# A change to a kernel

A Trainium2 kernel in raw Bass. Each change is traced through the code before it is run; then its result is given, and at the end why.

## The inputs

From the reference program:

~~~python
D_MODEL = 1024
BATCH = 1
SEQ = 256
DEPTH = 2
HEAD_DIM = 64
N_MIX_HEADS = D_MODEL // HEAD_DIM
A_Q_HEADS = N_MIX_HEADS // 2
A_KV_HEADS = 2
B_Q_HEADS = N_MIX_HEADS - A_Q_HEADS
B_KV_HEADS = 2
MIX_WIDTH = (A_Q_HEADS + B_Q_HEADS) * HEAD_DIM
QA_W = A_Q_HEADS * HEAD_DIM
KVA_W = A_KV_HEADS * HEAD_DIM
QB_W = B_Q_HEADS * HEAD_DIM
KVB_W = B_KV_HEADS * HEAD_DIM
IN_WIDTH = QA_W + 2 * KVA_W + QB_W + 2 * KVB_W
SPLITS = [QA_W, QA_W + KVA_W, QA_W + 2 * KVA_W, QA_W + 2 * KVA_W + QB_W,
          QA_W + 2 * KVA_W + QB_W + KVB_W]
BLOCK = 128
WINDOW = 128
GRID_W = 64
ROPE_THETA = 10000.0
ROPE_FREQS = HEAD_DIM // 4
PEER_HEADS = 8
PEER_NKEYS = 128
PEER_EXPERTS = PEER_NKEYS * PEER_NKEYS
PEER_DKEY = 256
PEER_TOPK = 16
PEER_CHUNK = 128
DEEPNORM_ALPHA = (2.0 * DEPTH) ** 0.25
DEEPNORM_BETA = (8.0 * DEPTH) ** -0.25
LN_EPS = 1e-5
RMS_EPS = 1e-6
NEG_INF = -1e30
DEPTH_2 = 1
MEM_LEN = 256
CONV_WIDTH = D_MODEL // 2
CONV_K = 3
ATT_HEADS = 8
KV_GROUPS = 2
def setup_inputs(seed=0):
    out = dict(first_inputs(seed))
    for name, value in second_inputs(seed + 1).items():
        if name != "x":
            out[name + "_2"] = value
    return out
def setup_inputs(seed=0):
    import zlib
    import numpy as np
    out = dict(_drawn_inputs(seed))
    spreads = {}
    factors = {'qn_g': 8.0,
     'kn_g': 7.188,
     'sink': 8.0,
     'gn_a_g': 3.714,
     'gn_b_g': 5.013,
     'pe_kc_2': 7.963}
    for name, (base, spread) in spreads.items():
        noise = np.random.default_rng([zlib.crc32(name.encode()), seed]).standard_normal(out[name].shape)
        drawn = base * np.exp(spread * noise) if base else spread * noise
        out[name] = __import__('jax').numpy.asarray(drawn.astype(out[name].dtype))
    for name, factor in factors.items():
        out[name] = (out[name] * factor).astype(out[name].dtype)
    return out
~~~

## The kernel

This version passes the check below. Parts that the changes do not touch are left out, as marked.

~~~python
import math
import numpy as np
import concourse.bass as bass
from concourse import mybir
from contextlib import ExitStack
P = 128
D = 1024
S = 256
DEPTH = 2
KB = D // P
TT = S // P
HD = 64
CW = 256
# ... lines 14 to 16 left out
QW = CHUNK // 4
# ... lines 18 to 23 left out
N_CONV, N_PROJ2 = 6, 6
# ... lines 25 to 36 left out
def build(nc, A, out):
    F32, U32, I32, F32R = mybir.dt.float32, mybir.dt.uint32, mybir.dt.int32, mybir.dt.float32r
    ALU, ACT, AX = mybir.AluOpType, mybir.ActivationFunctionType, mybir.AxisListType
    MUL, ADD, SUB, MAX = ALU.mult, ALU.add, ALU.subtract, ALU.max
    ctx = ExitStack()
    with ctx:
        def sb(name, shape, dt=F32):
            return ctx.enter_context(nc.sbuf_tensor(name, shape, dt))
        def sem(name):
            return ctx.enter_context(nc.semaphore(name))
# ... lines 47 to 60 left out
        wh = sb("wh", [P, 4, QW], F32R)
        wl = sb("wl", [P, 4, QW], F32R)
        xh = sb("xh", [P, KB, S], F32R)
        xl = sb("xl", [P, KB, S], F32R)
        gains0 = sb("gains0", [P, 2, D])
        gains1 = region(4352, 2, D)
        gains2 = region(10240, 1, D)
# ... lines 68 to 111 left out
        PS = ctx.enter_context(nc.psum_tensor("PS", [P, 8, 512], F32))
# ... lines 113 to 117 left out
        parts_ready = [sem(f"parts_ready{q}") for q in range(4)]
        parts_free = [sem(f"parts_free{q}") for q in range(4)]
# ... lines 120 to 124 left out
        src_ready = sem("src_ready")
# ... lines 126 to 130 left out
        gain_in = [sem(f"gain_in{s}") for s in range(4)]
        gain_free = [sem(f"gain_free{s}") for s in (0, 1)]
        consts_in = [sem(f"consts_in{i}") for i in range(24)]
# ... lines 134 to 137 left out
        arena_free = sem("arena_free")
# ... lines 139 to 167 left out
        ang_ready, trig_ready = sem("ang_ready"), sem("trig_ready")
# ... lines 169 to 171 left out
        pcT_ready, cmp_exp = sem("pcT_ready"), sem("cmp_exp")
        var2_ready, std2_ready = sem("var2_ready"), sem("std2_ready")
        silu_done, act_used = sem("silu_done"), sem("act_used")
        out_ready, out_done = sem("out_ready"), sem("out_done")
# ... lines 176 to 181 stand in the diff
        qkr = region(3072, TT, 640)
        tmp1 = region(28672, TT, D)
        tmp2 = region(30720, TT, D)
# ... lines 185 to 209 left out
        rope2 = region(12948, 2, 3, HD)
        angs = region(13332, 8, 96)
        pos_f = region(14100, 3)
        invf = region(14103, 32)
# ... lines 214 to 227 left out
        posv = region(16290, 3)
# ... lines 229 to 252 left out
        def _(sp):
            def stream(src, n):
                with sp.Fori(0, n // 2) as i:
                    for s in (0, 1):
                        sp.wait_ge(chunk_free[s], 2)
                        sp.sem_inc(chunk_free[s], -2)
                        sp.dma_start(ring[:, s, :], src(2 * i + s)).then_inc(chunk_in[s], 16)
            def load(src, s):
                sp.wait_ge(chunk_free[s], 2)
                sp.sem_inc(chunk_free[s], -2)
                sp.dma_start(ring[:, s, :], src).then_inc(chunk_in[s], 16)
            def gain(at, *rows, block2=False):
                sp.wait_ge(gain_free[at], 1)
                sp.sem_inc(gain_free[at], -1)
                dst = (gains0, gains1, gains2)[at + block2 * at]
                for i, g in enumerate(rows):
                    sp.dma_start(dst[:, i, 0:g.shape[-1]],
                                 g.partition_broadcast(P)).then_inc(gain_in[2 * at + i], 16)
# ... lines 271 to 273 left out
            for l in range(DEPTH):
                for s in (0, 1):
                    load(A["w_in"][l, s], s)
                sp.wait_ge(arena_free, 1)
                sp.sem_inc(arena_free, -1)
                sp.dma_start(memr[:, :, :], A["mem_2"][0].rearrange("(t p) d -> p t d", p=P)).then_inc(mem_in, 16)
                sp.dma_start(gainm[:, :], A["norm_mem_2"].partition_broadcast(P)).then_inc(memgain_in, 16)
# ... lines 281 to 342 left out
                with sp.Fori(0, N_BACK) as i:
# ... lines 344 to 347 left out
                for s in (0, 1):
                    load_v(NPAIR - 4 + s, s)
                gain(1, A["ln2_g"][l], A["ln2_b"][l])
# ... lines 351 to 357 stand in the diff
                    (peT[:, :, :], A["pe_2"]), (convw[:, :, :], A["conv_2"]),
                    (w2k[:, :, :, :], A["w2_2"]), (invf[:, :], A["c_invf"].partition_broadcast(P)))):
                sp.dma_start(dst, src).then_inc(consts_in[i], 16)
            sp.dma_start(pos_f[:, :].bitcast(I32), A["pos_2"]).then_inc(consts_in[8], 16)
            stream(lambda c: A["w_in_2"][2 + c], N_CONV + N_PROJ2 - 2)
            gain(0, A["norm_attn_out_2"])
            stream(lambda c: A["w1_2"][c], 8)
            gain(1, A["norm_mix_post_2"], block2=True)
# ... lines 366 to 390 left out
        def _(pool):
            def own(ins):
                ins.then_inc(pool_own, 1)
                pool.wait_ge(pool_own, 1)
                pool.sem_inc(pool_own, -1)
# ... lines 396 to 408 left out
            def power(n, at=0):
                pool.wait_ge(var_ready, 1)
                pool.sem_inc(var_ready, -1)
                pool.tensor_tensor(rstd[:, at:at + n], ve[:, at:at + n], mhalf[:, :].to_broadcast([P, n]),
                                   ALU.pow).then_inc(rstd_ready, 1)
            power(TT)
            def low(s, q, parts=3):
                pool.wait_ge(high_ready[q], 1)
                pool.sem_inc(high_ready[q], -1)
                part = pool.tensor_tensor(wl[:, q, :], ring[:, s, q * QW:(q + 1) * QW],
                                          wh[:, q, :].bitcast(F32), SUB)
                if q < parts - 1:
                    part.then_inc(parts_ready[q], 1)
                else:
                    own(part)
                    pool.sem_inc(parts_ready[q], 1)
                    pool.sem_inc(chunk_free[s], parts - 2)
            def chunk(s, parts=3):
                for q in range(parts):
                    low(s, q, parts)
# ... lines 429 to 437 left out
            for l in range(DEPTH):
# ... lines 439 to 449 left out
                for q in (0, 1):
                    pool.wait_ge(high_ready[q], 1)
                    pool.sem_inc(high_ready[q], -1)
                    pool.tensor_tensor(wl[:, q, :], ring[:, 0, q * QW:(q + 1) * QW],
                                       wh[:, q, :].bitcast(F32), SUB).then_inc(parts_ready[0] if q == 0 else pool_own, 1)
                pool.wait_ge(pool_own, 1)
                pool.sem_inc(pool_own, -1)
                pool.sem_inc(parts_ready[1], 1)
# ... lines 458 to 477 left out
                def kv_lows(s, q0):
                    for q in (q0, q0 + 1):
# ... lines 480 to 483 left out
                        if q < 3:
                            part.then_inc(parts_ready[q], 1)
                        else:
                            own(part)
                            pool.sem_inc(parts_ready[3], 1)
# ... lines 489 to 494 left out
                power(16)
                kv_lows(0, 2)
                power(4, 16)
                kv_lows(1, 0)
                power(4, 24)
# ... lines 500 to 507 stand in the diff
                    low(0, q, 4)
                power(TT)
                low(0, 3, 4)
                low_rest(N_WQ, 4)
                pool.sem_inc(pool_lows_done, 1)
                with pool.Fori(0, N_ROUTE // 2):
                    for s in (0, 1):
                        for q in (0, 2):
                            pool.wait_ge(high_ready[q], 1)
                            pool.sem_inc(high_ready[q], -1)
                            pool.tensor_tensor(wl[:, q, :], ring[:, s, q * QW:(q + 1) * QW],
                                               wh[:, q, :].bitcast(F32), SUB).then_inc(
# ... lines 520 to 522 left out
                        pool.sem_inc(parts_ready[2], 1)
# ... lines 524 to 548 left out
        def _(pe):
# ... lines 550 to 559 left out
            def to_xT(src):
                for t in range(TT):
                    pe.wait_ge(src_ready, 1)
                    pe.sem_inc(src_ready, -1)
                    transposes(2 + t, act_full, [(ps2(2 + t)[:, k * P:(k + 1) * P], src[:, t, k * P:(k + 1) * P])
                                                 for k in range(KB)])
            def xh_in(t):
                pe.wait_ge(xh_ready[t], 1)
                pe.sem_inc(xh_ready[t], -1)
# ... lines 569 to 613 stand in the diff
            def chunks(n, first, f, full):
                first(full)
                f(1, full)
                with pe.Fori(0, n // 2 - 1):
                    for s in (0, 1):
                        f(s, full)
            def rows_by_chunk(s, full, width=CW):
                pe.wait_ge(slot_free[s], 1)
                pe.sem_inc(slot_free[s], -1)
                for q in range(4):
                    pe.wait_ge(parts_ready[q], 1)
                    pe.sem_inc(parts_ready[q], -1)
# ... lines 626 to 631 left out
                    if q < 3:
                        last.then_inc(parts_free[q], 1)
                last.then_inc(full[s], 1)
            def chunk_by_cols(s, full):
                pe.wait_ge(slot_free[s], 1)
                pe.sem_inc(slot_free[s], -1)
                for q in range(4):
                    pe.wait_ge(parts_ready[q], 1)
                    pe.sem_inc(parts_ready[q], -1)
# ... lines 641 to 646 left out
                    if q < 3:
                        last.then_inc(parts_free[q], 1)
# ... lines 649 to 653 left out
            def weigh(begin=False, end=False):
                for j in range(2):
                    pe.wait_ge(wst_ready[j], 1)
                    pe.sem_inc(wst_ready[j], -1)
                    for c in range(2):
                        q = 2 * j + c
                        pe.wait_ge(parts_ready[q], 1)
                        pe.sem_inc(parts_ready[q], -1)
# ... lines 662 to 666 left out
                        if c == 0:
                            last.then_inc(parts_free[q], 1)
# ... lines 669 to 716 left out
            for l in range(DEPTH):
# ... lines 718 to 722 left out
                def turn_mem():
                    for t in range(TT):
                        pe.wait_ge(src_ready, 1)
                        pe.sem_inc(src_ready, -1)
# ... lines 727 to 729 left out
                pe.wait_ge(src_ready, 1)
                pe.sem_inc(src_ready, -1)
# ... lines 732 to 746 left out
                def kv_quarter(i):
# ... lines 748 to 755 left out
                    pe.wait_ge(parts_ready[q], 1)
                    pe.sem_inc(parts_ready[q], -1)
                    for b in range(2):
                        for k in range(2):
                            for j, (w, x) in enumerate(((wh, xh), (wh, xl), (wl, xh))):
                                cols = w[:, q, k * CW:(k + 1) * CW]
                                rows = x[:, 2 * q + k, :]
                                if l == 0:
                                    cols, rows = rows, cols
# ... lines 765 to 823 left out
                pe.wait_ge(src_ready, 1)
                pe.sem_inc(src_ready, -1)
# ... lines 826 to 846 left out
            pe.wait_ge(src_ready, 1)
            pe.sem_inc(src_ready, -1)
# ... lines 849 to 868 left out
            pe.wait_ge(src_ready, 1)
            pe.sem_inc(src_ready, -1)
# ... lines 871 to 893 left out
            pe.wait_ge(src_ready, 1)
            pe.sem_inc(src_ready, -1)
# ... lines 896 to 915 left out
            pe.wait_ge(src_ready, 1)
            pe.sem_inc(src_ready, -1)
# ... lines 918 to 930 left out
            for t in range(TT):
                pe.wait_ge(src_ready, 1)
                pe.sem_inc(src_ready, -1)
# ... lines 934 to 960 left out
        def _(act):
            def high(s, q):
                if q == 0:
                    act.wait_ge(chunk_in[s], 16)
                    act.sem_inc(chunk_in[s], -16)
# ... lines 966 to 972 stand in the diff
                    between()
                def chunk(c, s, later=True):
                    for q in range(3):
                        high(s, q)
                    if result:
                        result(c - 1, 1 - s)
# ... lines 979 to 987 stand in the diff
                        chunk(2 * i + 2, 0)
                if n % 2 == 0:
                    chunk(n - 1, 1)
                if result:
                    result(n - 1, (n - 1) % 2)
                if following:
                    for q in range(4):
                        high(n % 2, q)
                if late:
                    late(n - 2, n % 2)
                    late(n - 1, 1 - n % 2)
            def evac(s, dst, src, parts=None):
                act.wait_ge(act_full[s], 1)
                act.sem_inc(act_full[s], -1)
                if parts is not None:
                    act.sem_inc(parts_free[3], 1)
                act.activation(dst, src, ACT.Copy).then_inc(slot_free[s], 1)
# ... lines 1005 to 1011 left out
            def squares(src):
                act.wait_ge(sq_src, 1)
                act.sem_inc(sq_src, -1)
                act.activation(tmp2[:, 0, :], src, ACT.Square, accum_out=mv[:, 0, 0:1]).then_inc(sq_done, 1)
            def squares_to_xT():
                squares(h[:, 0, :])
                to_xT()
            def halves(s):
                return PS[:, 2 * s:2 * s + 2, 0:CW]
            def attention(units, scale, sink=lambda u: False, turned=None, beside=None):
                def exps(u):
# ... lines 1023 to 1025 left out
                    for r in range(4):
                        src = shf[:, u % 2, r, :] if raw is None else ps2(u % 2)[:, r * S:(r + 1) * S]
# ... lines 1028 to 1042 left out
                for u in range(units):
                    half = turned and u + 1 == units // 2
# ... lines 1045 to 1058 left out
            act.dma_start(qkg[:, :, :], A["qk_g"].partition_broadcast(P)).then_inc(consts_in[20], 16)
            act.dma_start(sinks[:, :, :], A["sink"].partition_broadcast(P)).then_inc(consts_in[21], 16)
            for q in range(4):
                act.sem_inc(parts_free[q], 1)
            act.sem_inc(kv_free, 1)
            for l in range(DEPTH):
# ... lines 1065 to 1075 left out
                def kv_done(u):
                    c = u // 2
                    if u % 2:
                        act.wait_ge(kv_full, 1)
                        act.sem_inc(kv_full, -1)
                        act.sem_inc(parts_free[3], 1)
# ... lines 1082 to 1112 left out
                def expert(c, s, j, first=False, kept=False):
                    act.wait_ge(act_full[j], 1)
                    act.sem_inc(act_full[j], -1)
                    act.sem_inc(parts_free[2 * j + 1], 1)
# ... lines 1117 to 1170 left out
                def cast(buf, j, first=False):
                    act.wait_ge(gated_ready[j], 1)
                    act.sem_inc(gated_ready[j], -1)
                    if not first:
                        act.wait_ge(wst_used[j], 1)
                        act.sem_inc(wst_used[j], -1)
                        act.sem_inc(parts_free[2 * j + 1], 1)
# ... lines 1178 to 1187 left out
                with act.Fori(0, N_BACK + 1):
                    for k in range(4):
                        weights(k % 2, back[k])
                for k in range(2):
                    weights(k, back[k])
                for j in range(2):
# ... lines 1194 to 1201 stand in the diff
                act.activation(angs[:, 7, :], angs[:, 3, :], ACT.Sin).then_inc(trig_ready, 1)
            def raw_out():
# ... lines 1204 to 1210 stand in the diff
            act.activation(gate[:, :, :], gate[:, :, :], ACT.Exp, scale=-1.0).then_inc(gate_exp, 1)
            for kv in range(2):
                act.wait_ge(act_full[kv], 1)
                act.sem_inc(act_full[kv], -1)
                act.sem_inc(chunk_free[1], 2)
                act.activation(hid[0:2 * NCMP, kv, :], PS[0:2 * NCMP, 2 * kv, 0:CW],
# ... lines 1217 to 1238 left out
            def silu(c, s):
                act.wait_ge(act_full[s], 1)
                act.sem_inc(act_full[s], -1)
                act.sem_inc(parts_free[3], 1)
# ... lines 1243 to 1255 left out
        def _(dve):
            def own(ins):
                ins.then_inc(dve_own, 1)
                dve.wait_ge(dve_own, 1)
                dve.sem_inc(dve_own, -1)
            def bc(ap, *shape):
                return ap.to_broadcast([P, *shape])
            def power(n, scale, eps, sums):
                dve.tensor_scalar(ve[:, 0:n], sums, scale, eps, MUL, ADD).then_inc(var_ready, 1)
                dve.wait_ge(rstd_ready, 1)
                dve.sem_inc(rstd_ready, -1)
            def layer_norm(src, dst, at, taken=None, to=src_ready):
# ... lines 1268 to 1275 left out
                dve.tensor_scalar(ve[:, 0:TT], mv[:, :, 1], 1.0, 1e-5, MUL, ADD).then_inc(var_ready, 1)
                for i in range(2):
                    dve.wait_ge(gain_in[2 * at + i], 16)
                    dve.sem_inc(gain_in[2 * at + i], -16)
                g = (gains0, gains1)[at]
                for t in range(TT):
                    own(dve.scalar_tensor_tensor(tmp2[:, t, :], src[:, t, :], mv[:, t, 0:1], g[:, 0, :], SUB, MUL))
                    if t == 0:
                        dve.wait_ge(rstd_ready, 1)
                        dve.sem_inc(rstd_ready, -1)
                    part = dve.scalar_tensor_tensor(dst[:, t, :], tmp2[:, t, :], rstd[:, t:t + 1], g[:, 1, :], MUL, ADD)
# ... lines 1287 to 1293 stand in the diff
                                             scale=1.0, scalar=0.0, op0=MUL, op1=ADD, accum_out=mv[:, t, 0:1])
                own(dve.engine_nop())
                power(TT, 1.0 / width, 1e-6, mv[:, :, 0])
                dve.wait_ge(gain_in[2 * at], 16)
                dve.sem_inc(gain_in[2 * at], -16)
                for t in range(TT):
                    part = dve.scalar_tensor_tensor(dst[:, t, 0:width], src[:, t, 0:width], rstd[:, t:t + 1],
                                                    (gains0, gains2)[at][:, 0, 0:width], MUL, MUL)
                    if ready:
                        part.then_inc(src_ready, 1)
                own(dve.engine_nop())
                dve.sem_inc(gain_free[at], 1)
            def sum_of_squares(src, t, to):
                dve.tensor_tensor_reduce(out=tmp2[:, t, 0:src.shape[-1]], in0=src, in1=src, scale=1.0, scalar=0.0,
                                         op0=MUL, op1=ADD, accum_out=to)
            def ask_power(sums):
                dve.tensor_scalar(ve[:, 0:TT], sums, 1.0 / D, 1e-6, MUL, ADD).then_inc(var_ready, 1)
# ... lines 1311 to 1319 stand in the diff
                for c in range(4):
                    s, cols = c % 2, slice(CW * c, CW * (c + 1))
                    if c:
                        low(s, 3)
                    take_rows(s)
                    own(dve.tensor_copy(o_all[:, :, cols], PS[:, 2 * s:2 * s + 2, 0:CW]))
# ... lines 1326 to 1332 left out
                    dve.tensor_tensor(o_all[:, :, cols], o_all[:, :, cols],
                                      bc(g[:, cols].unsqueeze(1), TT, CW), MUL)
                own(dve.engine_nop())
                dve.sem_inc(gain_free[at], 1)
                power_in()
                for t in range(TT):
                    part = dve.scalar_tensor_tensor(h[:, t, :], o_all[:, t, :], rstd[:, t:t + 1], h[:, t, :], MUL, ADD)
# ... lines 1340 to 1353 stand in the diff
                dve.scalar_tensor_tensor(dst[:, 1, :], h[:, 1, :], rstd[:, 1:2], g, MUL, MUL).then_inc(src_ready, 1)
                own(dve.engine_nop())
                dve.sem_inc(gain_free[at], 1)
            def residual_out(at):
                g = gain_of(at)
# ... lines 1359 to 1366 left out
                for t in range(TT):
                    dve.scalar_tensor_tensor(h[:, t, :], o_all[:, t, :], rstd[:, t:t + 1], h[:, t, :],
                                             MUL, ADD).then_inc(out_ready, 1)
            def take_rows(s):
                dve.wait_ge(dve_full[s], 1)
                dve.sem_inc(dve_full[s], -1)
                dve.sem_inc(parts_free[3], 1)
            def low(s, q, freed=1):
                dve.wait_ge(high_ready[q], 1)
                dve.sem_inc(high_ready[q], -1)
                part = dve.tensor_tensor(wl[:, q, :], ring[:, s, q * QW:(q + 1) * QW],
                                         wh[:, q, :].bitcast(F32), SUB)
                if q < 3:
                    part.then_inc(parts_ready[q], 1)
                else:
                    own(part)
                    dve.sem_inc(parts_ready[3], 1)
                    dve.sem_inc(chunk_free[s], freed)
# ... lines 1385 to 1420 left out
            def shift(u, s, scale, biased=None, sink=None):
# ... lines 1422 to 1433 left out
                if sink is not None:
                    dve.tensor_tensor(snk[:, u % 4, :], sink, mx[:, b, :], SUB).then_inc(sinkarg_ready, 1)
# ... lines 1436 to 1439 left out
            for s in (0, 1):
                dve.sem_inc(gain_free[s], 1)
# ... lines 1442 to 1444 left out
            dve.sem_inc(x_in, -16)
            layer_norm(h, h, 0)
            for i in (20, 21):
# ... lines 1448 to 1459 stand in the diff
                                    ).then_inc(slot_free[c % 2], 1)
                def values_of(ab):
                    at = 640 if ab == 0 else 1408
# ... lines 1463 to 1467 left out
                dve.sem_inc(src_ready, 1)
# ... lines 1469 to 1474 left out
                if l == 0:
                    for t in range(TT):
                        dve.tensor_tensor_reduce(out=tmp2[:, t, :], in0=memr[:, t, :], in1=memr[:, t, :],
                                                 scale=1.0, scalar=0.0, op0=MUL, op1=ADD, accum_out=mv[:, t, 0:1])
# ... lines 1479 to 1484 stand in the diff
                dve.wait_ge(memgain_in, 16)
                dve.sem_inc(memgain_in, -16)
                for t in range(TT):
                    dve.scalar_tensor_tensor(memr[:, t, :], memr[:, t, :], rstdm[:, t:t + 1], gainm,
                                             MUL, MUL).then_inc(src_ready, 1)
                def qk_squares(lo, hi):
                    qk = proj[:, :, lo:hi]
                    sq = tmp1[:, :, lo:hi]
                    own(dve.tensor_tensor(sq, qk, qk, MUL))
                    own(dve.tensor_reduce(ve[:, 0:20].rearrange("p (t h) -> p t h", t=TT)[:, :, lo // HD:hi // HD],
                                          sq.rearrange("p t (h d) -> p t h d", d=HD), AX.X, ADD))
# ... lines 1496 to 1502 stand in the diff
                qk_squares(512, 640)
                dve.tensor_scalar(ve2[:, :], ve[:, 0:20], 1.0 / HD, 1e-6, MUL, ADD).then_inc(var_ready, 1)
                values_of(0)
# ... lines 1506 to 1521 left out
                def finish(u, s):
# ... lines 1523 to 1541 left out
                    if u > 2:
                        own(dve.engine_nop())
                        c = slice(k, k + 4) if u > 3 else slice(0, 16)
                        dve.tensor_scalar(ve[:, c], ve[:, c], 1.0 / HD, 1e-6, MUL, ADD).then_inc(var_ready, 1)
                def late(u):
# ... lines 1547 to 1559 left out
                    if g:
                        part.then_inc(src_ready, 1)
                dve.wait_ge(gain_in[2], 16)
                dve.sem_inc(gain_in[2], -16)
                attention(8, first, finish, mem_lows, late, kv_lows)
                dve.sem_inc(gain_free[1], 1)
                low(0, 3)
                low_xT()
                for i in range(N_O // 2):
                    for s in (0, 1):
# ... lines 1570 to 1573 left out
                        dve.scalar_tensor_tensor(h[:, :, c], h[:, :, c], ALPHA,
                                                 PS[:, 2 * s:2 * s + 2, 0:CW], MUL,
                                                 ADD).then_inc(dve_own, 1)
# ... lines 1577 to 1687 left out
                dve.sem_inc(src_ready, 1)
# ... lines 1689 to 1733 left out
                def gated(c, buf, arrived, n, j):
                    if j == 0:
                        dve.wait_ge(arrived, n)
                        dve.sem_inc(arrived, -n)
                    a = buf[:, j * S:(j + 1) * S]
                    dve.tensor_tensor(a, a, arena[:, bass.ts(2 * c + j, S)], MUL).then_inc(gated_ready[j], 1)
                def stage(buf, j):
                    dve.wait_ge(cast_ready[j], 1)
                    dve.sem_inc(cast_ready[j], -1)
                    dve.tensor_tensor(wst[1][:, j, :], buf[:, j * S:(j + 1) * S], wst[0][:, j, :].bitcast(F32),
                                      SUB).then_inc(wst_ready[j], 1)
# ... lines 1745 to 1764 left out
                with dve.Fori(0, N_BACK) as i:
                    for k in range(4):
                        weights(k % 2, back[k], reloaded(4 * i + k + 1, (k + 1) % 4), acts_used[k])
# ... lines 1768 to 1819 stand in the diff
                    take_rows(s)
                    dve.tensor_copy(proj2[:, :, bass.ds(512 * i + 256 * s, 256)],
                                    PS[:, 2 * s:2 * s + 2, 0:CW]).then_inc(slot_free[s], 1)
            own(dve.engine_nop())
            dve.sem_inc(src_ready, 1)
# ... lines 1825 to 1828 left out
            dve.tensor_copy(proj2[:, :, 1024:1024 + CW], PS[:, 0:2, 0:CW]).then_inc(slot_free[0], 1)
# ... lines 1830 to 1861 left out
            dve.sem_inc(src_ready, 1)
# ... lines 1863 to 1894 left out
            dve.sem_inc(src_ready, 1)
# ... lines 1896 to 1920 left out
            for t, s in ((0, 1), (1, 0)):
# ... lines 1922 to 1926 left out
                dve.tensor_tensor(o_all[:, t, 0:512].rearrange("p (h d) -> p h d", d=HD),
                                  PS[:, 2 * s, :].rearrange("p (h d) -> p h d", d=HD),
                                  bc(dn_c[:, t, :].unsqueeze(2), 8, HD), MUL).then_inc(slot_free[s], 1)
            own(dve.engine_nop())
            dve.sem_inc(src_ready, 1)
# ... lines 1932 to 2040 left out
def layout(x):
    a = dict(shape_constants())
    heads = lambda at: [at + HD * i + j for i in PERM for j in range(HD)]
    cols = heads(768) + list(range(1280, 1536)) + heads(0) + list(range(512, 768))
# ... lines 2045 to 2061 left out
    cols = list(range(1536)) + heads(1536) + list(range(2048, w.shape[1]))
# ... lines 2063 to 2088 left out
~~~

## The check

Each version is built for the chip and then run in the instruction-level simulator with its race detector on. The run must end, and the outputs must be finite and agree with the reference within bounds. A version can fail by a data race, a semaphore race, a deadlock, NaN or inf, wrong values, a read of memory that it has not written, or a refusal by the build. The simulator fills memory that was never written with NaN and refuses most reads of bytes that still belong to an earlier tile. The race detector takes semaphore waits and drains, with what follows from them, as order. Queue order serves between TensorE's matmuls and transposes, except in the row-tile case below; on another engine it does not order a compute instruction's write after an earlier compute instruction's read, whatever the distance. It also counts as data races, when nothing orders them, two engines on one PSUM bank and 32-partition quadrant, reads included; two matmuls from different row tiles of one tiling mode into one bank and quadrant; and two Pool instructions in which different Q7 cores both read or both write the same 16 partitions, the cores being counted from each operand's start partition. A wait on an engine's compute instruction covers its earlier compute instructions. Most reads of SBUF or PSUM bytes last written under another tensor's name are refused, padding included.

## Change 1, to the kernel above

~~~diff
--- before.py
+++ after.py
@@ -176,6 +176,7 @@
         sq_src, sq_done = sem("sq_src"), sem("sq_done")
         acc_seen = sem("acc_seen")
         dve_lows_done = sem("dve_lows_done")
+        mixgain_in = sem("mixgain_in")
         x_in = sem("x_in")
         dve_own, act_own, pool_own = sem("dve_own"), sem("act_own"), sem("pool_own")
         proj = region(0, TT, 1536)
@@ -351,7 +352,7 @@
             stream(lambda c: A["w_in_2"][c], 2)
             sp.wait_ge(arena_free, 1)
             sp.sem_inc(arena_free, -1)
-            gain(1, A["norm_mix_pre_2"], block2=True)
+            sp.dma_start(gains2[:, 0, :], A["norm_mix_pre_2"].partition_broadcast(P)).then_inc(mixgain_in, 16)
             for i, (dst, src) in enumerate((
                     (causal[:, :, :], A["c_causal"]), (cmpbias[:, :, :], A["c_cmpbias"]),
                     (cmpmask[:, :, :], A["c_cmpmask"]), (hmask[:, :], A["c_hmask"]),
@@ -500,8 +501,8 @@
                 kv_lows(1, 2)
                 power(4, 20)
                 low(0, 0)
+                power(4, 28)
                 low(0, 1)
-                power(4, 28)
                 low(0, 2)
                 low_rest(N_O)
                 for q in range(3):
@@ -569,45 +570,57 @@
             def first_rows(full):
                 pe.wait_ge(slot_free[0], 1)
                 pe.sem_inc(slot_free[0], -1)
-                for t in range(TT):
-                    xh_in(t)
-                    for q in range(4):
-                        if t == 0:
-                            pe.wait_ge(parts_ready[q], 1)
-                            pe.sem_inc(parts_ready[q], -1)
-                        for k in range(2):
-                            for i, w in enumerate((wh, wl)):
-                                pe.matmul(PS[:, t, 0:CW], xh[:, 2 * q + k, t * P:(t + 1) * P],
-                                          w[:, q, k * CW:(k + 1) * CW], start=q + k + i == 0, stop=False)
+                def high(t, q):
+                    for k in range(2):
+                        for i, w in enumerate((wh, wl)):
+                            pe.matmul(PS[:, t, 0:CW], xh[:, 2 * q + k, t * P:(t + 1) * P],
+                                      w[:, q, k * CW:(k + 1) * CW], start=q + k + i == 0, stop=False)
+                xh_in(0)
+                for q in range(4):
+                    pe.wait_ge(parts_ready[q], 1)
+                    pe.sem_inc(parts_ready[q], -1)
+                    high(0, q)
+                xh_in(1)
+                for q in range(2):
+                    high(1, q)
                 for t in range(TT):
                     pe.wait_ge(slot_free[2 + t], 1)
-                    for q in range(4):
+                for q in range(4):
+                    if q > 1:
+                        high(1, q)
+                    for t in range(TT):
                         for k in range(2):
                             last = pe.matmul(PS[:, t, 0:CW], xl[:, 2 * q + k, t * P:(t + 1) * P],
                                              wh[:, q, k * CW:(k + 1) * CW], start=False, stop=q + k == 4)
-                        if t and q < 3:
-                            last.then_inc(parts_free[q], 1)
+                    if q < 3:
+                        last.then_inc(parts_free[q], 1)
                 last.then_inc(full[0], 1)
             def first_cols(full):
                 pe.wait_ge(slot_free[0], 1)
                 pe.sem_inc(slot_free[0], -1)
-                for t in range(TT):
-                    xh_in(t)
-                for q in range(4):
+                def cols(b, k):
+                    return slice(k * CW + b * P, k * CW + (b + 1) * P)
+                def high(q):
                     pe.wait_ge(parts_ready[q], 1)
                     pe.sem_inc(parts_ready[q], -1)
                     for b in range(2):
                         for k in range(2):
                             for i, w in enumerate((wh, wl)):
-                                pe.matmul(PS[:, b, 0:S], w[:, q, k * CW + b * P:k * CW + (b + 1) * P],
-                                          xh[:, 2 * q + k, :], start=q + k + i == 0, stop=False)
+                                pe.matmul(PS[:, b, 0:S], w[:, q, cols(b, k)], xh[:, 2 * q + k, :],
+                                          start=q + k + i == 0, stop=False)
+                for t in range(TT):
+                    xh_in(t)
+                for q in range(2):
+                    high(q)
                 for t in range(TT):
                     pe.wait_ge(slot_free[2 + t], 1)
                 for q in range(4):
+                    if q > 1:
+                        high(q)
                     for b in range(2):
                         for k in range(2):
-                            last = pe.matmul(PS[:, b, 0:S], wh[:, q, k * CW + b * P:k * CW + (b + 1) * P],
-                                             xl[:, 2 * q + k, :], start=False, stop=q + k == 4)
+                            last = pe.matmul(PS[:, b, 0:S], wh[:, q, cols(b, k)], xl[:, 2 * q + k, :], start=False,
+                                             stop=q + k == 4)
                     if q < 3:
                         last.then_inc(parts_free[q], 1)
                 last.then_inc(full[0], 1)
@@ -966,7 +979,8 @@
                 act.wait_ge(parts_free[q], 1)
                 act.sem_inc(parts_free[q], -1)
                 act.activation(wh[:, q, :], ring[:, s, q * QW:(q + 1) * QW], ACT.Copy).then_inc(high_ready[q], 1)
-            def high_parts(n, between=None, result=None, peel=0, late=None, following=False):
+            def high_parts(n, between=None, result=None, peel=0, late=None, following=False,
+                           mid=None):
                 for q in range(4):
                     high(0, q)
                 if between:
@@ -979,9 +993,11 @@
                     high(s, 3)
                     if late and later:
                         late(c - 2, s)
-                if peel:
-                    chunk(1, 1, False)
-                    chunk(2, 0)
+                for i in range(peel):
+                    chunk(2 * i + 1, 1, i > 0)
+                    chunk(2 * i + 2, 0)
+                if mid:
+                    mid()
                 if n > 2:
                     with act.Fori(peel, (n - 1) // 2) as i:
                         chunk(2 * i + 1, 1)
@@ -1194,8 +1210,7 @@
                     act.wait_ge(wst_used[j], 1)
                     act.sem_inc(wst_used[j], -1)
                     act.sem_inc(parts_free[2 * j + 1], 1)
-            def to_xT_and_trig():
-                squares_to_xT()
+            def trig():
                 act.wait_ge(ang_ready, 1)
                 act.sem_inc(ang_ready, -1)
                 act.activation(angs[:, 6, :], angs[:, 2, :], ACT.Sin)
@@ -1204,7 +1219,7 @@
                 for t in range(TT):
                     evac(t, kcvT[:, :, t * P:(t + 1) * P], ps2(t)[:, 0:2 * P].rearrange("p (k n) -> p k n", k=2))
                 act.drain().then_inc(evac_done, 1)
-            high_parts(N_CONV + N_PROJ2 - 2, to_xT_and_trig)
+            high_parts(N_CONV + N_PROJ2 - 2, squares_to_xT, peel=2, mid=trig)
             high_parts(2, raw_out)
             act.wait_ge(gate_arg, 1)
             act.sem_inc(gate_arg, -1)
@@ -1287,7 +1302,8 @@
                     if to is src_ready or t == 0:
                         part.then_inc(to, 1)
                 own(dve.engine_nop())
-                dve.sem_inc(gain_free[at], 1)
+                if to is src_ready:
+                    dve.sem_inc(gain_free[at], 1)
             def rms_norm(src, dst, at, width=D, ready=True):
                 for t in range(TT):
                     dve.tensor_tensor_reduce(out=tmp2[:, t, 0:width], in0=src[:, t, 0:width], in1=src[:, t, 0:width],
@@ -1311,9 +1327,10 @@
             def power_in():
                 dve.wait_ge(rstd_ready, 1)
                 dve.sem_inc(rstd_ready, -1)
-            def gain_of(at):
-                dve.wait_ge(gain_in[2 * at], 16)
-                dve.sem_inc(gain_in[2 * at], -16)
+            def gain_of(at, arrived=None):
+                arrived = arrived or gain_in[2 * at]
+                dve.wait_ge(arrived, 16)
+                dve.sem_inc(arrived, -16)
                 return (gains0, gains2)[at][:, 0, :]
             def residual_rows(at):
                 g = gain_of(at)
@@ -1340,14 +1357,14 @@
                     if t == 0:
                         part.then_inc(sq_src, 1)
                 own(dve.engine_nop())
-            def rms_shared(dst, at):
+            def rms_shared(dst, at, arrived=None):
                 sum_of_squares(h[:, 1, :], 1, mv[:, 1, 0:1])
                 own(dve.engine_nop())
                 dve.wait_ge(sq_done, 1)
                 dve.sem_inc(sq_done, -1)
                 ask_power(mv[:, :, 0])
                 low(0, 3)
-                g = gain_of(at)
+                g = gain_of(at, arrived)
                 own(dve.tensor_tensor(dst[:, 0, :], h[:, 0, :], g, MUL))
                 power_in()
                 dve.tensor_scalar(dst[:, 0, :], dst[:, 0, :], rstd[:, 0:1], None, MUL).then_inc(src_ready, 1)
@@ -1448,12 +1465,13 @@
                 dve.wait_ge(consts_in[i], 16)
                 dve.sem_inc(consts_in[i], -16)
             for l in range(DEPTH):
-                dve.sem_inc(arena_free, 1)
+                if l == 0:
+                    dve.sem_inc(arena_free, 1)
                 low(0, 3)
                 low_xT()
                 def take_proj(c):
                     at = (3 + c) % N_IN * CW
-                    if c:
+                    if 0 < c < 4:
                         low(c % 2, 3)
                     take_rows(c % 2)
                     dve.tensor_copy(proj[:, :, at:at + CW], PS[:, 2 * (c % 2):2 * (c % 2) + 2, 0:CW]
@@ -1479,6 +1497,7 @@
                     own(dve.engine_nop())
                     dve.tensor_scalar(rstdm[:, :], mv[:, :, 0], 1.0 / D, 1e-6, MUL, ADD).then_inc(memvar_ready, 1)
                 take_proj(3)
+                low(0, 3)
                 if l == 0:
                     dve.wait_ge(memrstd_ready, 1)
                     dve.sem_inc(memrstd_ready, -1)
@@ -1496,7 +1515,7 @@
                 own(dve.engine_nop())
                 qk_squares(0, 256)
                 take_proj(4)
-                own(dve.engine_nop())
+                low(1, 3)
                 qk_squares(256, 512)
                 take_proj(5)
                 own(dve.engine_nop())
@@ -1768,52 +1787,57 @@
                 for k in range(5):
                     weights(k % 2, back[k % 4], reloaded(4 * N_BACK + k + 1, (k + 1) % 4),
                             acts_used[k] if k < 2 else None)
+                own(dve.engine_nop())
+                dve.sem_inc(arena_free, 1)
                 weights(1, back[1])
                 dve.sem_inc(dve_lows_done, 1)
                 dve.wait_ge(acc_ready, 1)
                 dve.sem_inc(acc_ready, -1)
                 layer_norm(acc, h, 1, None, src_ready if l + 1 < DEPTH else sq_src)
-            dve.sem_inc(arena_free, 1)
-            rms_shared(tmp1, 1)
+            rms_shared(tmp1, 1, mixgain_in)
             low_xT()
-            for i in range(9):
-                dve.wait_ge(consts_in[i], 16)
-            own(dve.tensor_copy(posv[:, :], pos_f[:, :].bitcast(I32)))
             a3 = angs[:, :, :].rearrange("p q (a f) -> p q a f", a=3)
-            own(dve.tensor_tensor(a3[:, 0, :, :], bc(posv[:, :].unsqueeze(2), 3, 32),
-                                  bc(invf[:, :].unsqueeze(1), 3, 32), MUL))
-            magic = 1.5 * 2.0 ** 23
-            own(dve.tensor_scalar(angs[:, 1, :], angs[:, 0, :], 1 / (2 * math.pi), magic, MUL, ADD))
-            own(dve.tensor_scalar(angs[:, 1, :], angs[:, 1, :], magic, None, SUB))
-            c1 = 6.28125
-            c2 = round((2 * math.pi - c1) * 2 ** 20) / 2 ** 20
-            c3 = 2 * math.pi - c1 - c2
-            for at, (src, c) in enumerate(((0, c1), (2, c2), (3, c3))):
-                own(dve.scalar_tensor_tensor(angs[:, 2 + at, :], angs[:, 1, :], -c, angs[:, src, :], MUL, ADD))
-            pi = float(np.float32(3.1415925))
-            own(dve.tensor_scalar(angs[:, 2, :], angs[:, 4, :], pi, -pi, ALU.min, MAX))
-            own(dve.tensor_scalar(angs[:, 3, :], angs[:, 4, :], math.pi / 2, None, ADD))
-            own(dve.tensor_scalar(angs[:, 5, :], angs[:, 3, :], math.pi, -2 * math.pi, ALU.is_gt, MUL))
-            own(dve.tensor_tensor(angs[:, 3, :], angs[:, 3, :], angs[:, 5, :], ADD))
-            own(dve.tensor_scalar(angs[:, 3, :], angs[:, 3, :], pi, -pi, ALU.min, MAX))
-            dve.sem_inc(ang_ready, 1)
-            dve.wait_ge(trig_ready, 1)
-            dve.sem_inc(trig_ready, -1)
-            for half in range(2):
-                c = slice(32 * half, 32 * half + 32)
-                dve.tensor_copy(rope2[:, 0, :, c], a3[:, 7, :, :])
-                dve.tensor_scalar(rope2[:, 1, :, c], a3[:, 6, :, :], 1.0 if half else -1.0, None, MUL)
-            own(dve.engine_nop())
+            def reduced_angles():
+                for i in range(9):
+                    dve.wait_ge(consts_in[i], 16)
+                own(dve.tensor_copy(posv[:, :], pos_f[:, :].bitcast(I32)))
+                own(dve.tensor_tensor(a3[:, 0, :, :], bc(posv[:, :].unsqueeze(2), 3, 32),
+                                      bc(invf[:, :].unsqueeze(1), 3, 32), MUL))
+                magic = 1.5 * 2.0 ** 23
+                own(dve.tensor_scalar(angs[:, 1, :], angs[:, 0, :], 1 / (2 * math.pi), magic, MUL, ADD))
+                own(dve.tensor_scalar(angs[:, 1, :], angs[:, 1, :], magic, None, SUB))
+                c1 = 6.28125
+                c2 = round((2 * math.pi - c1) * 2 ** 20) / 2 ** 20
+                c3 = 2 * math.pi - c1 - c2
+                for at, (src, c) in enumerate(((0, c1), (2, c2), (3, c3))):
+                    own(dve.scalar_tensor_tensor(angs[:, 2 + at, :], angs[:, 1, :], -c, angs[:, src, :], MUL, ADD))
+            def angles():
+                pi = float(np.float32(3.1415925))
+                own(dve.tensor_scalar(angs[:, 2, :], angs[:, 4, :], pi, -pi, ALU.min, MAX))
+                own(dve.tensor_scalar(angs[:, 3, :], angs[:, 4, :], math.pi / 2, None, ADD))
+                own(dve.tensor_scalar(angs[:, 5, :], angs[:, 3, :], math.pi, -2 * math.pi, ALU.is_gt, MUL))
+                own(dve.tensor_tensor(angs[:, 3, :], angs[:, 3, :], angs[:, 5, :], ADD))
+                own(dve.tensor_scalar(angs[:, 3, :], angs[:, 3, :], pi, -pi, ALU.min, MAX))
+                dve.sem_inc(ang_ready, 1)
+            def tables():
+                dve.wait_ge(trig_ready, 1)
+                dve.sem_inc(trig_ready, -1)
+                for half in range(2):
+                    c = slice(32 * half, 32 * half + 32)
+                    dve.tensor_copy(rope2[:, 0, :, c], a3[:, 7, :, :])
+                    dve.tensor_scalar(rope2[:, 1, :, c], a3[:, 6, :, :], 1.0 if half else -1.0, None, MUL)
+                own(dve.engine_nop())
             def take_conv(s, at):
                 take_rows(s)
                 dve.tensor_copy(convT[:, at, :], PS[:, 2 * s:2 * s + 2, 0:S]).then_inc(slot_free[s], 1)
-            take_conv(0, slice(0, 2))
-            low(1, 3)
-            take_conv(1, slice(2, 4))
-            with dve.Fori(1, N_CONV // 2) as i:
-                for s in (0, 1):
-                    low(s, 3)
-                    take_conv(s, bass.ds(4 * i + 2 * s, 2))
+            beside = {1: reduced_angles, 2: angles}
+            for c in range(N_CONV):
+                if c:
+                    low(c % 2, 3)
+                if c in beside:
+                    beside[c]()
+                take_conv(c % 2, slice(2 * c, 2 * c + 2))
+            tables()
             with dve.Fori(0, (N_PROJ2 - 2) // 2) as i:
                 for s in (0, 1):
                     low(s, 3)
~~~

### Trace

1. Hunks in diff order:
   - New semaphore `mixgain_in`.
   - SP: the `norm_mix_pre_2` load goes to `gains2[:, 0, :]` without a `gain_free[1]` wait.
   - Pool: `power(4, 28)` moves before `low(0, 1)`.
   - PE: `first_rows` and `first_cols` regroup matmuls on banks 0 and 1, with `parts_ready`, `slot_free[2+t]` and `parts_free`.
   - ACT: `high_parts` gains `mid` and a `peel` loop; `trig` is split from `squares_to_xT`.
   - DVE `layer_norm` increments `gain_free` only for `src_ready`; `gain_of` and `rms_shared` take `arrived`.
   - DVE `arena_free` moves, and the lows of projection chunks 4 and 5 move.
   - DVE: angle work is split among the six unrolled convolution chunks, with `tables()` at the end.

2. `mixgain_in`: one DMA adds 16, and `gain_of(1, mixgain_in)` waits for 16 and subtracts 16. The shape is [P, 1024] on both sides. `arrived or gain_in[2 * at]` selects the new semaphore. It is used once, so no other increment can meet that wait.

3. `gain_free[1]`: before, the final `layer_norm` added 1, the removed `gain(1, ...)` took 1, `rms_shared` added 1, and the `norm_mix_post_2` load took 1. Now the final norm (`to=sq_src`) adds nothing, `rms_shared` adds 1 and the post load takes 1. Layer 0's last norm has `to=src_ready` and still adds 1. Could the post gain overwrite `gains2` too early? It waits for the increment after `own(dve.engine_nop())` in `rms_shared`, which covers both reads.

4. `arena_free` counts: SP takes 1 in layer 0, 1 in layer 1 and 1 in block two, which is 3. DVE gives 1 at layer 0's start and 1 at each layer's end, also 3. Layer 1's end increment cannot merge with the previous one: DVE has already passed `memgain_in`, and that DMA follows SP's subtraction.

5. Is the arena still read when it is released? `gated` reads `arena[:, bass.ts(2 * c + j, S)]`. The loop `for k in range(5)` passes `reloaded(...)`, while the last `weights(1, back[1])` passes none. Its body is left out, but this fits gating one pair ahead: ACT casts 4(N_BACK+1)+2 = 4N_BACK+6 pairs from `back`, and DVE calls `weights` 4N_BACK+5+1 times on `back`. The `own(dve.engine_nop())` before the increment completes the gated operations.

6. The release now precedes `layer_norm(acc, h, 1, ...)`, which reads `acc` and `gains1` and writes `tmp2`. `gains1` spans 4352 to 6400, and `tmp2` 30720 to 32768. The early DMA target `gains2` spans 10240 to 11264, `invf` starts at 14103, and `pos_f` at 14100: all disjoint. In layer 0 `memr` is squared into `tmp2`, so it has to be a different buffer. The places of `memr`, `gainm`, `acc`, `causal` and the remaining constants are on left-out lines. This is the main unseen risk; no printed range conflicts.

7. Pool order: can `power(4, 28)` before `low(0, 1)` close a cycle? Its `var_ready` comes from `finish(7)`, inside attention. `low(0, 1)` feeds the first output-projection chunk, whose matmuls follow attention. The other powers keep their relative order, so each `rstd` range still meets its own request. No printed producer of that request needs `low(0, 1)`.

8. `first_rows`: t=0 takes all four `parts_ready`, then `xh_in(1)`, then `high(1, 0)` and `high(1, 1)`. After the `slot_free[2]` and `slot_free[3]` waits come q=0 xl for both t, q=1 xl, then `high(1, 2)` plus xl, and `high(1, 3)` plus xl. Start is true once per bank, at q=k=i=0, before any xl product. Stop is true at q=3, k=1 for each t. `last` at the `parts_free[q]` increment is t=1, k=1, after every read of part q. Matmuls complete in program order, as the Trainium skill's TensorE page states.

9. `first_cols`: `high(0)` and `high(1)` come first, then the slot waits, then q=0 and q=1 xl, then 2 and 3 high followed by xl. `cols(b, k)` expands to the old slice. Does delaying `parts_ready[2]` and `[3]` past the slot waits hang? Where DVE lowers part 3 of chunk 0 here, it does `low(0, 3)` before `low_xT()`, and ACT makes all four highs of chunk 0 before `between()`. None needs a free from PE's first chunk.

10. ACT with n=10, peel=2: highs of 0, the xT work, chunks 1, 2, 3, 4, `trig`, `Fori(2, 4)` giving 5, 6, 7, 8, then chunk 9. That is ten chunks with slot parity kept. An older call with `peel=1` runs i=0 once with `later` False, as before.

11. DVE beside it: c=0 takes slot 0; c=1 does `low(1,3)`, `reduced_angles`, take; c=2 does `low(0,3)`, `angles` with `ang_ready`, take; c=3 low and take; c=4 low and take; c=5 low and take; then `tables`. ACT needs `parts_free[3]` from take c=3 for the high of chunk 4, and that take waits for nothing from `trig`. `low(1,3)` at c=5 needs ACT past `trig`, whose `ang_ready` came at c=2. No cycle exists.

12. Angle data: `angs` covers 13332 to 14100, `rope2` ends at 13332. Each dependent DVE operation is inside `own`. ACT reads rows 2 and 3 after `ang_ready` and writes 6 and 7; DVE reads those after `trig_ready`. `posv` is written in `reduced_angles` after the constants' waits. `angs` now lives across the takes c=1 to c=5; the place of `convT` is left out. The slices `2c:2c+2` reach 12, equal to the old final index 4*2+2+2.

13. Projection lows: chunks 1 to 3 are lowered inside `take_proj`, chunk 4 after `take_proj(3)`, chunk 5 after `take_proj(4)`. Is `wl[:, 3, :]` still read by PE? `take_rows` has waited for `dve_full` of the previous chunk, so that read is finished, and it has given `parts_free[3]` to ACT. The high of chunk 4 needs only chunk 3's frees and its DMA. `memvar_ready` is sent before the new wait, so Pool is not starved.

14. The removed `own(dve.engine_nop())` before `qk_squares(256, 512)`: the replacing `low(1, 3)` has q=3 and runs `own(part)`. That wait covers the earlier `proj` copy, so the read after write is ordered.

15. Counts, matmul groups and waits all balance. The riskiest new access is the early arena DMA beside the closing `layer_norm`. It is closed for gated reads by the `own(dve.engine_nop())` before `arena_free`, and for `gains1`, `tmp2` and `gains2` by their ranges; a hidden overlap would be a data race. The forecast is a pass.

Verdict before the run: it passes the check (chance of passing: 77 in 100).

### Result

The version passed the check. It also gave the right result on a Trainium2 chip.

## Why change 1 passed

A near version failed with a semaphore race:

~~~text
SemaphoreRace: DVE (I-15446) waits for semaphore $138 gain_in2 >= 16, which can be met by SP (I-682) (incremented it to 16) and also by SP (I-699) (incremented it to 32): on hardware the wait may pass after either.
~~~

From that version to this one:

~~~diff
--- before.py
+++ after.py
@@ -177,4 +177,5 @@
         acc_seen = sem("acc_seen")
         dve_lows_done = sem("dve_lows_done")
+        mixgain_in = sem("mixgain_in")
         x_in = sem("x_in")
         dve_own, act_own, pool_own = sem("dve_own"), sem("act_own"), sem("pool_own")
@@ -352,5 +353,5 @@
             sp.wait_ge(arena_free, 1)
             sp.sem_inc(arena_free, -1)
-            sp.dma_start(gains2[:, 0, :], A["norm_mix_pre_2"].partition_broadcast(P)).then_inc(gain_in[2], 16)
+            sp.dma_start(gains2[:, 0, :], A["norm_mix_pre_2"].partition_broadcast(P)).then_inc(mixgain_in, 16)
             for i, (dst, src) in enumerate((
                     (causal[:, :, :], A["c_causal"]), (cmpbias[:, :, :], A["c_cmpbias"]),
@@ -1327,7 +1328,8 @@
                 dve.wait_ge(rstd_ready, 1)
                 dve.sem_inc(rstd_ready, -1)
-            def gain_of(at):
-                dve.wait_ge(gain_in[2 * at], 16)
-                dve.sem_inc(gain_in[2 * at], -16)
+            def gain_of(at, arrived=None):
+                arrived = arrived or gain_in[2 * at]
+                dve.wait_ge(arrived, 16)
+                dve.sem_inc(arrived, -16)
                 return (gains0, gains2)[at][:, 0, :]
             def residual_rows(at):
@@ -1356,5 +1358,5 @@
                         part.then_inc(sq_src, 1)
                 own(dve.engine_nop())
-            def rms_shared(dst, at):
+            def rms_shared(dst, at, arrived=None):
                 sum_of_squares(h[:, 1, :], 1, mv[:, 1, 0:1])
                 own(dve.engine_nop())
@@ -1363,5 +1365,5 @@
                 ask_power(mv[:, :, 0])
                 low(0, 3)
-                g = gain_of(at)
+                g = gain_of(at, arrived)
                 own(dve.tensor_tensor(dst[:, 0, :], h[:, 0, :], g, MUL))
                 power_in()
@@ -1793,5 +1795,5 @@
                 dve.sem_inc(acc_ready, -1)
                 layer_norm(acc, h, 1, None, src_ready if l + 1 < DEPTH else sq_src)
-            rms_shared(tmp1, 1)
+            rms_shared(tmp1, 1, mixgain_in)
             low_xT()
             a3 = angs[:, :, :].rearrange("p q (a f) -> p q a f", a=3)
~~~

The weak place is the `norm_mix_pre_2` load. It no longer takes `gain_free[1]`, and `arena_free` now comes before `layer_norm(acc, h, 1, ...)`. SP can therefore issue it while that norm's wait on `gain_in[2]`, for `A["ln2_g"][l]`, is still open. The old `gain(1, ..., block2=True)` was held back by the `gain_free[1]` increment at the norm's end, after that wait and its subtraction.

The near version posted the new load on `gain_in[2]`. Its message shows just this: a DVE wait for 16 that I-682 (reaching 16) or I-699 (reaching 32) can meet. Likely I-682 is the last `ln2_g` load, I-699 the `norm_mix_pre_2` load and I-15446 the wait in `layer_norm`; the message gives engines, instruction numbers and the semaphore, not source lines. The differing lines move the load and its wait, through `gain_of(at, arrived)`, to `mixgain_in`, which has one producer and one wait. The rule, from the message, is that a wait must not be one that either of two unordered transfers can meet. The Trainium skill's DMA page likewise says that two DMAs in flight on one semaphore can pass a wait before the first has landed.

The later `norm_mix_post_2` load may keep `gain_in[2]`: it still takes `gain_free[1]`, given at the end of `rms_shared`.

The trace in hindsight. The forecast was right. Steps 2 and 3 decided it: one increment and one wait on `mixgain_in`, and a post load still ordered by `gain_free[1]`. Neither spelled out that the `ln2_g` load would have shared `gain_in[2]`. The recount holds: three `arena_free` increments and takes, 4N_BACK+6 pairs from `back` on both engines, and ten chunks with `Fori(2, 4)`. Step 5 leaned on the left-out body of `weights`, steps 6 and 12 on unprinted places of `acc`, the constants and `convT`, and step 7 on left-out attention lines. The checker's pass settles the doubt of a reported race or deadlock there; the chip run adds a right result.

To carry over. When a load stops waiting for a buffer's free semaphore, check whether that wait also kept its completion semaphore to one transfer at a time. If an earlier wait on it may still be open, and the load is not ordered after the transfer which that wait counts, a semaphore of its own keeps the load from meeting that wait.
